# A change to a kernel

A Trainium2 kernel in raw Bass. Each change is traced through the code before it is run; then its result is given, and at the end why.

## The inputs

From the reference program:

~~~python
D_MODEL = 1024
BATCH = 1
SEQ = 512
DEPTH = 2
CHUNK = 64
NORM_EPS = 1e-6
CONV_K = 4
D_FF = 2816
N_MOD = 9
GDN_HEADS = 4
GDN_DK = 128
GDN_DV = 128
GDN_WIDTH = GDN_HEADS * GDN_DV
GDN_CONV_CH = 2 * GDN_HEADS * GDN_DK + GDN_WIDTH
MLA_HEADS = 4
MLA_Q_RANK = 384
MLA_KV_RANK = 256
MLA_NOPE = 128
MLA_ROPE = 64
MLA_DV = 128
MLA_WIDTH = MLA_HEADS * MLA_DV
ROPE_THETA = 10000.0
Q_BLOCK = 128
MIX_WIDTH = GDN_WIDTH + MLA_WIDTH
EVEN_SPLITS = (GDN_CONV_CH, GDN_WIDTH, GDN_HEADS, GDN_HEADS, MLA_Q_RANK, MLA_KV_RANK, MLA_ROPE)
EVEN_IN = GDN_CONV_CH + GDN_WIDTH + 2 * GDN_HEADS + MLA_Q_RANK + MLA_KV_RANK + MLA_ROPE
SSD_D_INNER = 2 * D_MODEL
SSD_HEADDIM = 64
SSD_HEADS = SSD_D_INNER // SSD_HEADDIM
SSD_GROUPS = 4
SSD_STATE = 128
SSD_CONV_CH = SSD_D_INNER + 2 * SSD_GROUPS * SSD_STATE
ODD_SPLITS = (SSD_D_INNER, SSD_CONV_CH, SSD_HEADS)
ODD_IN = SSD_D_INNER + SSD_CONV_CH + SSD_HEADS
N_EVEN = (DEPTH + 1) // 2
N_ODD = DEPTH // 2
~~~

The reference program's inputs, by name, type and shape:

~~~text
x: float32 [1, 512, 1024]
c: float32 [1, 1024]
positions: int32 [1, 512]
ada_w: float32 [2, 1024, 9216]
ada_b: float32 [2, 9216]
norm_g: float32 [2, 3, 1024]
ffn_w1: float32 [2, 2, 1024, 2816]
ffn_w3: float32 [2, 2, 1024, 2816]
ffn_w2: float32 [2, 2, 2816, 1024]
ev_w_in: float32 [1, 1024, 2760]
gdn_conv_w: float32 [1, 4, 1536]
gdn_A_log: float32 [1, 4]
gdn_dt_bias: float32 [1, 4]
gdn_norm_g: float32 [1, 128]
mla_q_norm_g: float32 [1, 384]
mla_w_uq: float32 [1, 384, 4, 192]
mla_kv_norm_g: float32 [1, 256]
mla_w_ukv: float32 [1, 256, 4, 256]
ev_w_out: float32 [1, 1024, 1024]
ssd_w_in: float32 [1, 1024, 5152]
ssd_conv_w: float32 [1, 4, 3072]
ssd_conv_b: float32 [1, 3072]
ssd_A_log: float32 [1, 32]
ssd_dt_bias: float32 [1, 32]
ssd_D: float32 [1, 32]
ssd_norm_g: float32 [1, 2048]
ssd_w_out: float32 [1, 2048, 1024]
final_g: float32 [1024]
~~~

## The kernel

This version passes the check below. Parts that the changes do not touch are left out, as marked.

~~~python
from contextlib import ExitStack
import numpy as np
import concourse.bass as bass
from concourse import mybir
F32 = mybir.dt.float32
F32R = mybir.dt.float32r
BF16 = mybir.dt.bfloat16
I32 = mybir.dt.int32
U8 = mybir.dt.uint8
ALU = mybir.AluOpType
ACT = mybir.ActivationFunctionType
AX_X = mybir.AxisListType.X
P = 128
D = 1024
SEQ = 512
DEPTH = 2
D_FF = 2816
EPS = 1e-6
KT = D // P
FT = D_FF // P
CH = 128
NB = SEQ // CH
HEADS = 4
GDN_TILES = 3 * HEADS
EV_FIRST = 1 + 3 + 2 + 1
EV_TILES = EV_FIRST + GDN_TILES + HEADS
MLA_RANKS = (384, 256)
SSD_H = 32
SSD_G = 4
SSD_XT = 16
SSD_CONV = SSD_XT + 2 * SSD_G
OD_TILES = 1 + SSD_CONV + SSD_XT
RAW, HL = 4, 2
BIG_NEG = -3.0e38
LEVELS = [1, 2, 4, 8, 16, 32, 64]
PI = float(np.float32(3.1415925))
ROUND = 12582912.0
# ... lines 38 to 54 left out
ADA_COLS = 384
ADA_G = 3 * D // ADA_COLS
ADA_SLOTS = KT * ADA_COLS // SEQ
ADA_NORM = -(-2 * D // ADA_COLS)
ADA_AT = {"down0": (8, 4), "down1": (24, 2), "down2": (32, 4)}
# ... lines 60 to 65 left out
NVEC = _c
# ... lines 67 to 69 left out
MIDS = 44
NT0 = MIDS - KT
class Tally:
    def __init__(self, sem, n=0):
        self.sem, self.n, self.k = sem, n, 0
    def inc(self, ins):
        ins.then_inc(self.sem, 1)
        self.n = self.n + 1
        self.k += 1
    def enter(self, i, per):
        self.base, self.per, self.k0 = self.n, per, self.k
        self.n = self.base + i * per
    def leave(self, count):
        assert self.k - self.k0 == self.per, (self.k - self.k0, self.per)
        self.n = self.base + count * self.per
def one(ap):
    return ap.rearrange("p a n -> p (a n)")
def build(nc, src, out, dbg):
    ctx = ExitStack()
    with ctx:
        def sb(name, shape, dt=F32):
            return ctx.enter_context(nc.sbuf_tensor(name, shape, dt))
        def sem(name):
            return ctx.enter_context(nc.semaphore(name))
        with nc.sbuf_tensor("h_f", [P, 16, SEQ], F32) as h_f:
            pass
        with nc.sbuf_tensor("ada_w_sb", [P, 2, KT, ADA_COLS], F32) as ada_sb:
# ... lines 97 to 99 left out
        with nc.sbuf_tensor("mid_f", [P, MIDS, SEQ], F32) as mid:
            pass
        mid_hi = sb("mid_hi", [P, FT, SEQ], F32R)
        mid_lo = sb("mid_lo", [P, FT, SEQ], F32R)
        x = sb("x_sb", [P, KT, SEQ])
        raw = sb("weight_raw", [P, RAW, 11 * P])
        whi = sb("weight_hi", [P, HL, 11 * P], F32R)
        wlo = sb("weight_lo", [P, HL, 11 * P], F32R)
        ada_acc = sb("ada_acc", [P, 2, ADA_COLS])
        tmp = sb("tmp", [P, 2, SEQ])
        gate_s = sb("gate_s", [P, 2, SEQ])
        sq = sb("sq", [P, 2, SEQ])
        ssacc = sb("ssacc", [P, SEQ])
        rstd = sb("rstd", [P, SEQ])
        vec = sb("vec", [P, NVEC])
        mod = sb("mod", [P, 144])
        moda = sb("moda", [P, 48])
        cact = sb("cact", [P, KT])
        ident = sb("ident", [P, P])
        ones = sb("ones", [P, P])
        tri = sb("tri", [P, P])
        rot = sb("rot", [P, P])
        ident_b = sb("ident_b", [P, P], BF16)
        neg_b = sb("neg_b", [P, P], BF16)
        pos_b = sb("pos_b", [P, P], BF16)
        lvl = sb("lvl", [P, 2 * len(LEVELS), P], U8)
        qmask = sb("qmask", [P, P])
        pos = sb("pos", [P, SEQ], I32)
        small = sb("small", [P, 10, P])
        cols = sb("cols", [P, 16])
        hstate = sb("hstate", [P, NB - 1, SEQ])
        epsc = sb("epsc", [P, 4])
        pick = sb("pick", [96, 32], BF16)
        ps = [ctx.enter_context(nc.psum_tensor(f"bank{i}", [P, SEQ], F32)) for i in range(8)]
        const_in = sem("const_in"); vec_in = sem("vec_in"); x_in = sem("x_in"); stored = sem("stored"); dbg_out = sem("dbg_out")
        raw_full = [sem(f"raw_full{i}") for i in range(RAW)]
        hi_done = sem("weight_hi_done"); lo_done = sem("weight_lo_done")
        unit_done = sem("unit_done"); act_hi = sem("act_weight_hi")
        ada_full = [sem("ada_full0"), sem("ada_full1")]
        ada_first_full = [sem(f"ada_first_full{g}") for g in range(ADA_G)]
        ada_done = sem("ada_acc_done"); mod_sum = sem("mod_summed")
        consts = sem("consts_ready"); cact_done = sem("cact_done")
        x_ready = sem("x_ready"); sq_done = sem("sq_done"); ss_add = sem("ss_add"); ss_sum = sem("ss_summed")
        rstd_ready = sem("rstd_ready"); ln_ready = sem("ln_ready")
        ht_ready = sem("h_scaled"); hhi_done = sem("h_hi_done"); hlo_done = sem("h_lo_done")
        silu_done = sem("silu_done"); prod_done = sem("prod_done")
        midhi_done = sem("mid_hi_done"); midlo_done = sem("mid_lo_done")
        dve_step = sem("dve_step"); act_step = sem("act_step")
        out_ready = sem("out_ready")
        S = {}
        def named(*names):
            for n in names:
                S[n] = sem(n)
        named("evin_free", "evsilu", "z_silu", "gate_a", "l2sq", "l2ln", "l2sum", "l2r", "l2done", "ba_t", "ba_sb", "ba_e", "g_done",
              "gc_ps", "gc_sb", "gcrow_ps", "gcrow_sb", "glast_ps", "gcols", "gcols2",
# ... lines 155 to 165 left out
        def vcol(name, i=0):
            return vec[:, VEC[name] + i:VEC[name] + i + 1]
        block = ctx.enter_context(nc.Block())
        def used(u):
            return u + 1 + HL
        def x_at(n, m):
            return KT * n + m + 1
        def ss_at(n, m):
            return KT * n + m + 1 + 2
        def gd(name):
            i = ["beta", "g", "gc", "nbeta", "nbe", "ke", "egl", "ngc", "eg", "glast", "z", "t0", "t1", "t2", "t3",
                 "t4", "t5"].index(name)
            return small[:, i // 8, (i % 8) * 16:(i % 8) * 16 + 16]
        def sd(name):
            return small[:, ["dt", "da", "acs", "nacs", "de", "cd", "t0", "t1", "t2", "t3"].index(name), :]
# ... lines 181 to 183 left out
        lvl_in = h_f[:, 12:16, :].rearrange("p a n -> p (a n)")[:, 0:2 * len(LEVELS) * P].bitcast(I32)
        def ada_first(g):
            slot = ADA_SLOTS * g if g <= ADA_NORM else 16
            return mid[:, slot:slot + ADA_SLOTS, :].rearrange("p a n -> p (a n)").rearrange("p (k n) -> p k n", k=KT)
        def norm_t(kt):
            return mid[:, NT0 + kt, :]
        def xde_at(q):
            return rstd[:, :] if q % 2 == 0 else acc_flat
        def hst(g, b):
            return h_f[:, 8 + 3 * (g % 2) + b - 1, :]
        def xtok(g, b):
            return h_f[:, 4 * (g % 2) + b, :]
        def g_at(h):
            return gate_s[:, h % 4, :] if h % 4 < 2 else h_f[:, 12 + h % 4, :]
# ... lines 198 to 204 left out
        def aux_bank(n):
            return ps[3 if n % 2 == 0 else 7]
        def state_no(g, b):
            return 3 * g + b
        def chunk(b):
            return slice(b * CH, (b + 1) * CH)
        NQ = len(LEVELS) * HEADS
        inv_seq = [(lv, h) for lv in range(len(LEVELS)) for h in range(HEADS)]
        def lat_hi(q):
            return mid_hi[:, LAT_HI + q, :]
        def lat_lo(q):
            return mid_lo[:, CQ0 + q - FT, :]
        sine, cosine, rope_t = hstate[:, 0, :], hstate[:, 1, :], hstate[:, 2, :]
        att_seq = [(h, b) for h in range(HEADS) for b in range(NB)]
        NA = len(att_seq)
        PIECES = [(kind, b) for b in range(NB) for kind in ("old", "new", "out") if b or kind != "old"]
# ... lines 221 to 223 left out
        def pj_ready(t):
            u, v = PHASES["uq"][0], PHASES["ukv"][0]
            if t < 6:
                return (unit_done, used(u + t // 2)) if t % 2 else (S["pj_ps"], t // 2 + 1)
            if t < 10:
                return (unit_done, used(v)) if t == 9 else (S["pj_ps"], t - 6 + 4)
            return (unit_done, used(v + 1)) if t == 13 else (S["pj_ps"], t - 10 + 7)
        @block.sync
        def _(sp):
            def unit(u, w_ap, nk):
                u0, di = u
                s = u0 % RAW
                sp.wait_ge(lo_done, u0 + di + 1)
                sp.dma_start(raw[:, s, 0:nk * P], w_ap).then_inc(raw_full[s], 16)
            def run(name, w, f=None, extra=None):
                u0, n, nk = PHASES[name]
                n4 = n // 4 if n >= 8 else 0
                def at(j):
                    a = w[f] if f is not None else w
                    return a[bass.ds(j, 1), :, :].rearrange("a p n -> (a p) n")
                if n4:
                    with sp.Fori(0, n4) as i:
                        for j in range(4):
                            unit((u0 + j, i * 4), at(i * 4 + j), nk)
# ... lines 248 to 251 left out
            def ada(g0, gi):
                sp.wait_ge(ada_done, g0 + gi + 1)
                sp.dma_start(ada_sb[:, g0 % 2, :, :],
                             src["ada"][bass.ds(g0 + gi, 1), :, :].rearrange("a p (k n) -> (a p) k n", k=KT)
                             ).then_inc(ada_full[g0 % 2], 16)
            def ada_extra(name):
                g0, per = ADA_AT[name]
                u0 = PHASES[name][0]
                def extra(i, j):
                    if j == 1:
                        sp.wait_ge(unit_done, used(u0 - 1))
                    if j in (1, 3):
                        h = per // 2
                        for q in range(h):
                            ada(g0 + (j // 2) * h + q, i * per)
                return extra
            def ada_start(g):
                sp.dma_start(ada_first(g), src["ada"][g].rearrange("p (k n) -> p k n", k=KT)).then_inc(ada_first_full[g], 16)
            for g in range(ADA_NORM):
                ada_start(g)
            u0, n, nk = PHASES["up0"]
            for j in range(4):
                sp.dma_start(raw[:, j, 0:nk * P], src["up"][0, j]).then_inc(raw_full[j], 16)
            sp.wait_ge(ada_done, ADA_NORM + 2)
            sp.wait_ge(hlo_done, KT)
            for g in range(ADA_NORM, ADA_G):
                ada_start(g)
            with sp.Fori(1, n // 4) as i:
                for j in range(4):
                    unit((u0 + j, i * 4), src["up"][0][bass.ds(i * 4 + j, 1), :, :].rearrange("a p n -> (a p) n"), nk)
            run("down0", src["down"], 0, ada_extra("down0"))
            run("ev_in", src["ev_in"])
            run("uq", src["uq"])
            run("ukv", src["ukv"])
            run("ev_out", src["ev_out"])
            run("up1", src["up"], 1)
            run("down1", src["down"], 1, ada_extra("down1"))
            run("up2", src["up"], 2)
            run("down2", src["down"], 2, ada_extra("down2"))
            run("od_in", src["od_in"])
            run("od_out", src["od_out"])
            run("up3", src["up"], 3)
            run("down3", src["down"], 3)
            for kt in range(KT):
                sp.wait_ge(out_ready, kt + 1)
                sp.dma_start(out[kt], mid[:, kt, :]).then_inc(stored, 16)
            sp.wait_ge(stored, 16 * KT)
        @block.gpsimd
        def _(pool):
            pool.sem_inc(lo_done, RAW)
            def unit(u0, di, nk, a0, p0):
                s, h = u0 % RAW, u0 % HL
                if a0 is None:
                    pool.wait_ge(raw_full[s], (u0 // RAW + 1) * 16 + di * (16 // RAW))
                    pool.wait_ge(unit_done, u0 + di + 1)
                    pool.tensor_tensor(whi[:, h, 0:nk * P], raw[:, s, 0:nk * P], ones[:, 0:1].to_broadcast([P, nk * P]),
                                       ALU.mult).then_inc(hi_done, 1)
                    pool.wait_ge(hi_done, p0 + di + 1)
                else:
                    pool.wait_ge(act_hi, a0 + di + 1)
                pool.tensor_tensor(wlo[:, h, 0:nk * P], raw[:, s, 0:nk * P], whi[:, h, 0:nk * P].bitcast(F32),
                                   ALU.subtract).then_inc(lo_done, 1)
            def ssd_core():
                pool.wait_ge(S["cb_sb"], SSD_G)
                def add(j):
                    g, t = divmod(j, 4)
                    pool.wait_ge(S["ysq"], j + 1)
                    if t:
                        if t > 1:
                            pool.wait_ge(S["yss"], 3 * g + t - 1)
                        acc = mid[:, SZ0 + 4 * g, :]
                        pool.tensor_tensor(acc, acc, mid[:, SZ0 + j, :], ALU.add).then_inc(S["yss"], 1)
                for j in range(SSD_XT):
                    for h in (2 * j, 2 * j + 1):
                        pool.wait_ge(S["L_sb"], h + 1)
                        if h >= 4:
                            pool.wait_ge(S["yd_ps"], h - 3)
                        pool.tensor_tensor(g_at(h), tmp[:, h % 2, :], mid[:, B0 + h // 8, :], ALU.mult).then_inc(S["G_sb"], 1)
                    if j >= 2:
                        add(j - 2)
                add(SSD_XT - 2)
                add(SSD_XT - 1)
            for name, (u0, n, nk) in PHASES.items():
                n4 = n // 4 if n >= 8 else 0
                a0, p0 = HI_AT[name]
                def at(j, di):
                    unit(u0 + j, di, nk, None if a0 is None else a0 + j, None if p0 is None else p0 + j)
                first = 0
                if name == "od_out":
                    at(0, 0)
                    at(1, 0)
                    ssd_core()
                    at(2, 0)
                    at(3, 0)
                    first = 1
                if n4:
                    with pool.Fori(first, n4) as i:
                        for j in range(4):
                            at(j, i * 4)
                for j in range(4 * n4, n):
                    at(j, 0)
        @block.tensor
        def _(pe):
            mm = pe.matmul
            pe.sem_inc(unit_done, HL)
            pe.sem_inc(mod_sum, 2)
            pe.wait_ge(consts, 1)
            def split_ready(u0, di):
                pe.wait_ge(lo_done, u0 + di + 1 + RAW)
            def passes(bank, u0, k, hi, lo, start, stop, w_at=None):
                s = u0 % HL
                c = slice(k * P, (k + 1) * P) if w_at is None else w_at
                mm(bank, wlo[:, s, c], hi, start=start, stop=False)
                mm(bank, whi[:, s, c], lo, start=False, stop=False)
                return mm(bank, whi[:, s, c], hi, start=False, stop=stop)
            def first_pair(u0, n):
                for w in range(2):
                    split_ready(u0 + w, 0)
                for k in range(KT):
                    c = slice(k * P, (k + 1) * P)
                    pe.wait_ge(hhi_done, KT * n + k + 1)
                    for w in range(2):
# ... lines 374 to 380 left out
            def ffn_up(f):
                u0, n, nk = PHASES[f"up{f}"]
                q0 = FT * f
                def body(i, first):
                    for t in range(2):
                        pe.wait_ge(prod_done, q0 + i * 2 + t + 1)
                        if first and t == 0:
                            first_pair(u0, {0: 0, 1: 2, 2: 3, 3: 5}[f])
                            continue
                        for w in range(2):
                            uu = u0 + 2 * t + w
                            split_ready(uu, i * 4)
                            for k in range(KT):
                                last = passes(ps[2 * t + w][:, :], uu, k, h_hi[:, k, :], h_lo[:, k, :], k == 0, k == KT - 1)
                            last.then_inc(unit_done, 1)
                body(0, True)
                with pe.Fori(1, n // 4) as i:
                    body(i, False)
            def mod_group(g0, gi):
                pe.wait_ge(ada_done, g0 + gi + 1 + 2)
                for c in range(3):
                    last = mm(ps[6][:, bass.ds(3 * g0 + c + gi * 3, 1)],
                              ada_acc[:, g0 % 2, c * P:(c + 1) * P], ones[:, 0:1], start=True, stop=True)
                last.then_inc(mod_sum, 1)
            def ffn_down(f):
                name = f"down{f}"
                u0, n, nk = PHASES[name]
                nv = {0: 1, 1: 3, 2: 4, 3: 6}[f]
                def body(i, first):
                    for t in range(2):
                        pe.wait_ge(x_ready, x_at(nv, 0) + i * 2 + t - 2)
                        for w in range(2):
                            uu = u0 + 2 * t + w
                            split_ready(uu, i * 4)
                            if first and t == 0:
                                pe.wait_ge(midlo_done, FT * f + 11 * (w + 1))
                            for k in range(11):
                                kk = 11 * w + k
                                last = passes(ps[4 + t][:, :], uu, k, mid_hi[:, kk, :], mid_lo[:, kk, :], kk == 0, kk == 21)
                            last.then_inc(unit_done, 1)
                        if name in ADA_AT:
                            g0, per = ADA_AT[name]
                            for q in range(per // 2):
                                mod_group(g0 + t * (per // 2) + q, i * per)
                body(0, True)
                with pe.Fori(1, n // 4) as i:
                    body(i, False)
            def norm_sum(n):
                pe.wait_ge(ss_add, ss_at(n, KT - 1))
                mm(ps[7][:, :], ones[:, :], ssacc[:, :], start=True, stop=True).then_inc(ss_sum, 1)
            for m in range(KT):
                pe.wait_ge(sq_done, m + 1)
                mm(ps[7][:, :], ones[:, :], sq[:, m % 2, :], start=m == 0, stop=m == KT - 1).then_inc(ss_add, 1)
            for g in range(ADA_NORM):
                mod_group(g, 0)
            ffn_up(0)
            for g in range(ADA_NORM, ADA_G):
                mod_group(g, 0)
            ffn_down(0)
            norm_sum(1)
            u0, n, nk = PHASES["ev_in"]
            def proj_tile(u0, j, di, bank, free, freed):
                pe.wait_ge(free, freed + di + 1)
                split_ready(u0 + j, di)
                for k in range(KT):
                    last = passes(ps[bank][:, :], u0 + j, k, h_hi[:, k, :], h_lo[:, k, :], k == 0, k == KT - 1)
                last.then_inc(unit_done, 1)
            def latent_sum(a, nt):
                for t in range(nt):
                    q = 3 * a + t
                    pe.wait_ge(S["rsq"], q + 1)
                    if q >= 3:
                        pe.wait_ge(S["rln"], 1)
                    mm(ps[6][:, :], ones[:, :], sq[:, q % 2, :], start=t == 0, stop=t == nt - 1).then_inc(S["rsum"], 1)
            pe.wait_ge(S["evin_free"], 2)
            first_pair(u0, 1)
# ... lines 457 to 460 left out
            for b in range(NB):
                last = pe.transpose(ps[7][:, 8 * b:8 * b + 8], rows[0:8, b * CH:(b + 1) * CH], ident[0:8, 0:8])
            last.then_inc(S["ba_t"], 1)
            latent_sum(1, 2)
# ... lines 465 to 467 left out
            def l2_sums(t0):
                for t in range(t0, t0 + 4):
                    pe.wait_ge(S["l2sq"], t + 1)
                    if t >= 4:
                        pe.wait_ge(S["l2ln"], t - 3)
                    mm(ps[4 + t % 4][:, :], ones[:, :], mid[:, L2 + t, :], start=True, stop=True).then_inc(S["l2sum"], 1)
            pe.wait_ge(S["g_done"], 1)
            mm(ps[4][:, 0:16], tri[:, :], gd("g"), start=True, stop=True).then_inc(S["gc_ps"], 1)
            for k in range(HEADS):
                j = EV_FIRST + GDN_TILES + k
# ... lines 478 to 494 left out
            def pj_bank():
                if tile >= 4:
                    pe.wait_ge(S["pj_free"], tile - 3)
                else:
                    pe.wait_ge(S["l2ln"], 5 + tile)
                return ps[4 + tile % 4][:, :]
# ... lines 501 to 536 left out
            for h in range(HEADS):
# ... lines 538 to 561 left out
                if h < 3:
                    if h:
                        pe.wait_ge(S["rope"], h)
                    mm(ps[7][:, :], rot[:, :], mid[:, (QPE0, QPE0 + 1, KPE)[h], :], start=True, stop=True).then_inc(S["rot_ps"], 1)
            pe.wait_ge(S["hd_free"], 4 * HEADS)
            pe.wait_ge(S["hd_exp"], 3 * HEADS)
            def inv_y(q):
                lv, h = inv_seq[q]
                pe.wait_ge(S["inv_up"], q + 1)
                if q >= 2:
                    pe.wait_ge(S["y_sb"], q - 1)
                for b in range(NB):
                    tok = chunk(b)
                    last = mm(ps[q % 2][:, tok], h_f[:, 0 + h, tok], mid[:, MT0 + h, tok], start=True, stop=True)
                last.then_inc(S["y_ps"], 1)
# ... lines 577 to 596 left out
            def scan_piece(kind, b):
# ... lines 598 to 621 left out
                elif kind == "sums":
                    for h in (b, b + 1):
                        pe.wait_ge(S["osq"], h + 1)
                        if h >= 2:
                            pe.wait_ge(S["oln"], h - 1)
                        mm(ps[h % 2][:, :], ones[:, :], mid[:, Q0 + h, :], start=True, stop=True).then_inc(S["osum"], 1)
            def att_scores(q):
                h, b = att_seq[q]
                nk = (b + 1) * CH
                tok = chunk(b)
                half = slice(64 * (h % 2), 64 * (h % 2) + 64)
                if q >= 2:
                    pe.wait_ge(S["sc_exp"], q - 1)
                bank = ps[2 + q % 2][:, 0:nk]
                mm(bank, mid[:, QN0 + h, tok], mid[:, KN0 + h, 0:nk], start=True, stop=False)
                mm(bank, mid[half, QPE0 + h // 2, tok], mid[half, KPE, 0:nk], start=False, stop=True).then_inc(S["sc_ps"], 1)
            def att_turn(q):
                h, b = att_seq[q]
                pe.wait_ge(S["sc_norm"], q + 1)
                if q >= 2:
                    pe.wait_ge(S["pt_sb"], q - 1)
                for kb in range(b + 1):
                    last = pe.transpose(ps[4 + q % 2][:, chunk(kb)], probs[q % 2][:, chunk(kb)], ident[:, :])
                last.then_inc(S["pt_ps"], 1)
            def att_values(q):
                h, b = att_seq[q]
                pe.wait_ge(S["pt_sb"], q + 1)
                if b == 0 and h >= 2:
                    pe.wait_ge(S["av_lo"], h - 1)
                for kb in range(b + 1):
                    last = mm(ps[6 + h % 2][:, chunk(b)], mid[:, VM0 + kb, h * P:(h + 1) * P], probs_t[q % 2][:, chunk(kb)],
                              start=kb == 0, stop=kb == b)
                last.then_inc(S["av_ps"], 1)
# ... lines 655 to 691 left out
            def before_core(k):
                if k == 1:
                    pe.wait_ge(S["da_sb"], 1)
                    mm(ps[5][:, 0:P], tri[:, :], sd("da"), start=True, stop=True).then_inc(S["acs_ps"], 1)
                elif k == 2:
                    pe.wait_ge(S["acs_sb"], 1)
# ... lines 698 to 701 left out
                    last.then_inc(S["acr_ps"], 1)
                    mm(ps[7][:, 0:P], ident[:, P - 1:P].to_broadcast([P, P]), sd("acs"), start=True, stop=True).then_inc(S["acl_ps"], 1)
                elif 4 <= k < 4 + NB - 1:
                    b = k - 4
# ... lines 706 to 732 left out
            def ssd_L(h):
                if h >= 2:
                    pe.wait_ge(S["L_sb"], h - 1)
                mm(ps[h % 2][:, :], pick[:, h:h + 1].to_broadcast([96, P]), decay_rows, start=True, stop=False)
                mm(ps[h % 2][:, :], ident_b[:, :], neg_b[:, :].unsqueeze(1).to_broadcast([P, NB, P]), start=False, stop=True
                   ).then_inc(S["L_ps"], 1)
            def ssd_E(j):
                if j:
                    pe.wait_ge(S["E_sb"], j)
                if j % 4 == 0 and j > 4:
                    pe.wait_ge(S["yln"], j // 4 - 1)
                for par in range(2):
                    last = mm(ps[2][64 * par:64 * par + 64, CH:SEQ], pick[:, 2 * j + par:2 * j + par + 1].to_broadcast([96, 64]),
                              decay_rows[:, CH:SEQ], start=True, stop=True)
                last.then_inc(S["E_ps"], 1)
            def aux(n):
                kind, g, b = aux_all[n]
                if n >= 2:
                    pe.wait_ge(S["aux_sb"], n - 1)
                if kind == "tok":
                    for t in range(4):
                        last = pe.transpose(aux_bank(n)[:, t * P:(t + 1) * P], mid[:, 4 * g + t, chunk(b)], ident[:, :])
                else:
                    pe.wait_ge(S["xde"], state_no(g, b) + 1)
                    last = mm(aux_bank(n)[:, :], mid[:, MIDS - 4 + b, g * P:(g + 1) * P], xde_at(state_no(g, b)), start=True, stop=True)
                last.then_inc(S["aux_ps"], 1)
# ... lines 759 to 776 left out
            def group_sum(g):
                pe.wait_ge(S["yss"], 3 * g + 3)
                pe.wait_ge(S["E_sb"], min(4 * g + 8, SSD_XT))
                mm(ps[2][:, :], ones[:, :], mid[:, SZ0 + 4 * g, :], start=True, stop=True).then_inc(S["ysum"], 1)
            ssd_L(0)
            ssd_L(1)
# ... lines 783 to 806 left out
                    split_ready(uu, 0)
                    for k in range(8):
                        kk = 8 * w + k
                        if m == 0:
                            pe.wait_ge(S["ylo"], kk + 1)
                        last = passes(ps[4 + m % 2][:, :], uu, k, mid_hi[:, kk, :], mid_lo[:, kk, :], kk == 0, kk == 15)
                    last.then_inc(unit_done, 1)
            norm_sum(5)
            ffn_up(3)
            ffn_down(3)
            norm_sum(6)
        @block.scalar
        def _(act):
            fn = act.activation
            step = Tally(act_step)
            act.dma_start(vec[:, :], src["vec"]).then_inc(vec_in, 16)
            for d, a in ((ident[:, :], src["ident"]), (ones[:, :], src["ones"]),
                         (tri[:, :], src["tri"]), (rot[:, :], src["rot"]), (qmask[:, :], src["qmask"]),
                         (tmp[:, 0, 0:P], src["neg"]), (tmp[:, 0, P:2 * P], src["pos_mask"]),
                         (lvl_in, src["lvl"])):
                act.dma_start(d, a).then_inc(const_in, 16)
            act.dma_start(pos[:, :], src["positions"].to_broadcast([P, SEQ])).then_inc(const_in, 16)
            for kt in range(KT):
                act.dma_start(x[:, kt, :], src["x"][kt]).then_inc(x_in, 16)
            act.wait_ge(vec_in, 16)
            fn(cact[:, :], vec[:, VEC["c"]:VEC["c"] + KT], ACT.Silu).then_inc(cact_done, 1)
            act.wait_ge(x_in, 16 * KT)
            def squares(n, m, dm):
                act.wait_ge(x_ready, x_at(n, m) + dm)
                act.wait_ge(ss_add, KT * n + m + 1 + dm)
                fn(sq[:, m % 2, :], x[:, bass.ds(m + dm, 1), :].rearrange("p a n -> p (a n)"), ACT.Square
                   ).then_inc(sq_done, 1)
            def inv_root(dst, bank, n_mean, read, ready, count):
                fn(dst, bank, ACT.Ln, bias=epsc[:, 0:1], scale=1.0 / n_mean).then_inc(read, 1)
                act.wait_ge(read, count)
                fn(dst, dst, ACT.Exp, scale=-0.5).then_inc(ready, 1)
            def norm(n):
                if n:
                    act.wait_ge(ss_sum, n)
                else:
                    act.wait_ge(ss_add, ss_at(0, KT - 1))
                inv_root(rstd[:, :], ps[7][:, :], D, ln_ready, rstd_ready, n + 1)
                if n < 6:
                    for kt in range(KT):
                        act.wait_ge(ht_ready, KT * n + kt + 1)
                        fn(h_hi[:, kt, :], norm_t(kt), ACT.Identity,
                           bias=mod[:, 24 * n + kt:24 * n + kt + 1]).then_inc(hhi_done, 1)
            def weight_hi(name, j, di=0):
                u0, n, nk = PHASES[name]
                s = (u0 + j) % RAW
                act.wait_ge(raw_full[s], ((u0 + j) // RAW + 1) * 16 + di * (16 // RAW))
                act.wait_ge(unit_done, u0 + j + di + 1)
                act.copy(whi[:, (u0 + j) % HL, 0:nk * P], raw[:, s, 0:nk * P]).then_inc(act_hi, 1)
            def ffn_up(f):
                name = f"up{f}"
                u0, n, nk = PHASES[name]
                q0 = FT * f
                def body(i, ahead):
                    for t in range(2):
                        ahead(i, t, 0)
                        act.wait_ge(unit_done, used(u0 + 2 * t) + i * 4)
                        act.wait_ge(prod_done, q0 + t + 1 + i * 2)
                        fn(gate_s[:, t, :], ps[2 * t][:, :], ACT.Silu).then_inc(silu_done, 1)
                        ahead(i, t, 1)
                        act.wait_ge(prod_done, q0 + t + 3 + i * 2)
                        act.copy(one(mid_hi[:, bass.ds(i * 2 + t, 1), :]), tmp[:, t, :]).then_inc(midhi_done, 1)
                with act.Fori(0, n // 4 - 1) as i:
                    body(i, lambda i, t, w: weight_hi(name, 2 * t + w + 2, i * 4))
                last = n // 4 - 1
                body(last, lambda i, t, w: weight_hi(name, n - 2 + w) if t == 0 else weight_hi(f"down{f}", w))
            def first_hi(following, w):
                if following:
                    weight_hi(following, w)
            def ffn_down(f, nv, following):
                name = f"down{f}"
                with act.Fori(0, KT // 2 - 1) as i:
                    for t in range(2):
                        weight_hi(name, 2 * t + 2, i * 4)
                        weight_hi(name, 2 * t + 3, i * 4)
                        squares(nv, t, i * 2)
                weight_hi(name, 14)
                weight_hi(name, 15)
                squares(nv, KT - 2, 0)
                first_hi(following, 0)
                squares(nv, KT - 1, 0)
                first_hi(following, 1)
# ... lines 893 to 918 left out
            fn(gd("t2"), gd("t0"), ACT.Exp, scale=-1.0).then_inc(S["gate_a"], 1)
            fn(cols[:, 0:4], vec[:, VEC["g_alog"]:VEC["g_alog"] + 4], ACT.Exp).then_inc(S["gate_a"], 1)
            with act.Fori(0, 3) as i:
                for j in range(4):
# ... lines 923 to 928 left out
            for t in range(8):
                act.wait_ge(S["l2sum"], t + 1)
                fn(mid[:, L2 + t, :], ps[4 + t % 4][:, :], ACT.Ln, bias=epsc[:, 0:1]).then_inc(S["l2ln"], 1)
            for t in range(8):
                act.wait_ge(S["l2ln"], t + 1)
                fn(mid[:, L2 + t, :], mid[:, L2 + t, :], ACT.Exp, scale=-0.5,
                   bias=epsc[:, 1:2] if t < HEADS else epsc[:, 2:3]).then_inc(S["l2r"], 1)
            act.wait_ge(S["gcols"], 1)
            fn(gd("ke"), gd("t0"), ACT.Exp).then_inc(S["gate_a"], 1)
# ... lines 938 to 944 left out
            for h in range(HEADS):
# ... lines 946 to 955 left out
                last.then_inc(S["hd_exp"], 1)
                fn(tmp[:, h % 2, :], ps[2][:, :], ACT.Exp).then_inc(S["hd_exp"], 1)
            for q in range(NQ):
                act.wait_ge(S["y_ps"], q + 1)
                act.copy(h_f[:, 8 + q % HEADS, :], ps[q % 2][:, :]).then_inc(S["y_sb"], 1)
            scale = float((P + 64) ** -0.5)
            def scan_piece(kind, b):
                if kind == "new":
                    act.wait_ge(S["vn_ps"], b + 1)
                    if b:
                        act.wait_ge(S["o_ps"], b)
                    act.copy(tmp[:, 1, :], ps[0][:, :]).then_inc(S["vn_sb"], 1)
                elif kind == "out":
                    act.wait_ge(S["o_ps"], b + 1)
# ... lines 970 to 975 left out
                elif kind == "sums":
                    for h in (b, b + 1):
                        act.wait_ge(S["osum"], h + 1)
                        fn(mid[:, K0 + h, :], ps[h % 2][:, :], ACT.Ln, bias=epsc[:, 0:1], scale=1.0 / P).then_inc(S["oln"], 1)
                    if b:
                        for h in range(HEADS):
# ... lines 982 to 1027 left out
            fn(sd("t2"), sd("t1"), ACT.Exp, scale=-1.0).then_inc(S["dt_a"], 1)
            fn(sd("t3")[:, 0:SSD_H], vec[:, VEC["s_alog"]:VEC["s_alog"] + SSD_H], ACT.Exp).then_inc(S["dt_a"], 1)
            for k in range(SSD_XT):
                n_odd = 1 + SSD_CONV + k
# ... lines 1032 to 1041 left out
            def ssd_L(h):
                act.wait_ge(S["L_ps"], h + 1)
                if h >= 2:
                    act.wait_ge(S["G_sb"], h - 1)
                for b in range(NB):
                    c = SSD_H * b + h
                    last = fn(tmp[:, h % 2, chunk(b)], ps[h % 2][:, chunk(b)], ACT.Exp, bias=sd("nacs")[:, c:c + 1])
                last.then_inc(S["L_sb"], 1)
            def ssd_E(j):
                act.wait_ge(S["E_ps"], j + 1)
                if j >= 2:
                    act.wait_ge(S["y_done"], j - 1)
                fn(sq[:, j % 2, CH:SEQ], ps[2][:, CH:SEQ], ACT.Exp).then_inc(S["E_sb"], 1)
            def ssd_square(j):
                act.wait_ge(S["y_done"], j + 1)
                fn(mid[:, SZ0 + j, :], mid[:, j, :], ACT.Square).then_inc(S["ysq"], 1)
            def group_root(g):
                act.wait_ge(S["ysum"], g + 1)
                inv_root(mid[:, SZ0 + 4 * g + 1, :], ps[2][:, :], 4 * P, S["yln"], S["yrr"], g + 1)
# ... lines 1061 to 1082 left out
            first_hi("up3", 1)
            norm(5)
            ffn_up(3)
            ffn_down(3, 6, None)
            norm(6)
        @block.vector
        def _(dve):
            tt, ts, stt = dve.tensor_tensor, dve.tensor_scalar, dve.scalar_tensor_tensor
            step = Tally(dve_step)
            def own(ins):
                step.inc(ins)
                dve.wait_ge(step.sem, step.n)
            for sm, k in ((x_ready, KT), (ada_done, 2), (ss_add, 2), (prod_done, 2), (S["evin_free"], 4),
                          (S["odin_free"], 4)):
                dve.sem_inc(sm, k)
            dve.memset(epsc[:, 0:1], EPS)
            dve.memset(epsc[:, 1:2], float(-0.5 * np.log(128.0)))
            dve.memset(epsc[:, 2:3], 0.0)
            dve.wait_ge(const_in, 16 * 9)
            dve.tensor_copy(ident_b[:, :], ident[:, :])
            dve.tensor_copy(neg_b[:, :], tmp[:, 0, 0:P])
            dve.tensor_copy(pos_b[:, :], tmp[:, 0, P:2 * P])
            dve.tensor_copy(lvl[:, :, :].rearrange("p a n -> p (a n)"), lvl_in)
            own(tt(hstate[0:96, 0, 0:32], ident[0:96, 0:32], ident[0:96, 32:64], ALU.add))
            own(tt(pick[:, :], hstate[0:96, 0, 0:32], ident[0:96, 64:96], ALU.add))
            own(dve.memset(ssacc[:, :], 0.0))
            dve.sem_inc(consts, 1)
            def add_square(n, m, dm):
                dve.wait_ge(sq_done, KT * n + m + 1 + dm)
                dve.wait_ge(ss_add, KT * n + m + 2 + dm)
                tt(ssacc[:, :], ssacc[:, :], sq[:, m % 2, :], ALU.add).then_inc(ss_add, 1)
            def ada_group(g0, gi):
                s = g0 % 2
                if g0 < ADA_G:
                    dve.wait_ge(ada_first_full[g0], 16)
                    w = ada_first(g0)
                else:
                    dve.wait_ge(ada_full[s], 16 * ((g0 - ADA_G) // 2 + 1) + gi * 8)
                    w = ada_sb[:, s, :, :]
                dve.wait_ge(mod_sum, g0 + 1 + gi)
                acc = ada_acc[:, s, :]
                own(ts(acc, w[:, 0, :], cact[:, 0:1], None, ALU.mult))
                for k in range(1, KT):
                    ins = stt(out=acc, in0=w[:, k, :], scalar=cact[:, k:k + 1], in1=acc, op0=ALU.mult, op1=ALU.add)
                    if k < KT - 1:
                        own(ins)
                ins.then_inc(ada_done, 1)
            def take_mod(s, last):
                dve.wait_ge(mod_sum, ADA_G * (last + 1) + 2)
                c = slice(24 * s, 24 * s + 24)
                b0 = VEC["ada_b"] + 24 * s
                own(tt(mod[:, c], ps[6][:, c], vec[:, b0:b0 + 24], ALU.add))
                g0 = VEC["norm_g"] + KT * s
                own(stt(out=moda[:, KT * s:KT * s + KT], in0=mod[:, 24 * s + 8:24 * s + 16], scalar=1.0,
                        in1=vec[:, g0:g0 + KT], op0=ALU.add, op1=ALU.mult))
                if s not in (0, 1, 4):
                    g = mod[:, 24 * s + 16:24 * s + 24]
                    own(ts(g, g, 0.5, None, ALU.mult))
            def residual(nv, bank, m, dm):
                xm = one(x[:, bass.ds(m + dm, 1), :])
                g0 = 24 * (nv - 1) + 16 + m
                stt(out=xm, in0=bank, scalar=mod[:, bass.ds(g0 + dm, 1)], in1=xm, op0=ALU.mult, op1=ALU.add
                    ).then_inc(x_ready, 1)
# ... lines 1146 to 1159 left out
            def ffn_up(f, between=()):
                u0, n, nk = PHASES[f"up{f}"]
                q0 = FT * f
                def body(i):
                    for t in range(2):
                        dve.wait_ge(silu_done, q0 + t + 1 + i * 2)
                        dve.wait_ge(unit_done, used(u0 + 2 * t + 1) + i * 4)
                        tt(tmp[:, t, :], gate_s[:, t, :], ps[2 * t + 1][:, :], ALU.mult).then_inc(prod_done, 1)
                        dve.wait_ge(midhi_done, q0 + t + 1 + i * 2)
                        k = bass.ds(i * 2 + t, 1)
                        tt(one(mid_lo[:, k, :]), tmp[:, t, :], one(mid_hi[:, k, :]).bitcast(F32), ALU.subtract
                           ).then_inc(midlo_done, 1)
                        dve.wait_ge(midlo_done, q0 + t + 1 + i * 2)
                for i, work in enumerate(between):
                    body(i)
                    work()
                with dve.Fori(len(between), n // 4) as i:
                    body(i)
            def ffn_down(f):
                name = f"down{f}"
                u0 = PHASES[name][0]
                nv = {0: 1, 1: 3, 2: 4, 3: 6}[f]
                if nv > 1:
                    dve.wait_ge(ss_sum, nv - 1)
                own(dve.memset(ssacc[:, :], 0.0))
                g0, per = ADA_AT.get(name, (0, 0))
                with dve.Fori(0, KT // 2) as i:
                    step.enter(i, per * (KT - 1))
                    for t in range(2):
                        for q in range(per // 2):
                            ada_group(g0 + t * (per // 2) + q, i * per)
                        dve.wait_ge(unit_done, used(u0 + 2 * t + 1) + i * 4)
                        residual(nv, ps[4 + t][:, :], t, i * 2)
                        add_square(nv, t, i * 2)
                    step.leave(KT // 2)
                made = {"down0": (1, 2), "down1": (3,), "down2": (4, 5)}.get(name, ())
                for s in made:
                    take_mod(s, made[-1])
            def conv(bank, t, tile, w, n_tiles, bias):
                def tap(j):
                    return vec[:, bass.ds(VEC[w] + j * n_tiles + tile, 1)]
                own(ts(t, bank, tap(3), None if bias is None else vec[:, bass.ds(VEC[bias] + tile, 1)],
                       ALU.mult, ALU.add) if bias is not None else ts(t, bank, tap(3), None, ALU.mult))
                for j in (2, 1, 0):
                    d = 3 - j
                    ins = stt(out=t[:, d:SEQ], in0=bank[:, 0:SEQ - d], scalar=tap(j), in1=t[:, d:SEQ],
                              op0=ALU.mult, op1=ALU.add)
                    if j:
                        own(ins)
                return ins
            def split_rows(bank, n, done):
                part = [slice(r, r + n) for r in (0, 32, 64)]
                own(dve.memset(decay_rows, 0.0))
                for r in part:
                    own(dve.tensor_copy(decay_rows[r, :], bank[r, :]))
                for r in part[1:]:
                    own(tt(sq[r, 0, :], bank[r, :], decay_rows[r, :], ALU.subtract))
                    own(dve.tensor_copy(decay_rows[r, :], sq[r, 0, :]))
                r = part[2]
                own(tt(sq[r, 0, :], sq[r, 0, :], decay_rows[r, :], ALU.subtract))
                dve.tensor_copy(decay_rows[r, :], sq[r, 0, :]).then_inc(done, 1)
            def softplus(dst, z, u, a, b, c, m):
                own(ts(a, u, 2.0, None, ALU.add))
                own(dve.reciprocal(b, a))
                own(tt(a, u, b, ALU.mult))
                own(tt(b, a, a, ALU.mult))
                own(ts(c, b, 1.0 / 15, None, ALU.mult))
                for k in (13, 11, 9, 7, 5, 3):
                    own(stt(out=c, in0=c, scalar=1.0 / k, in1=b, op0=ALU.add, op1=ALU.mult))
                own(stt(out=c, in0=c, scalar=1.0, in1=a, op0=ALU.add, op1=ALU.mult))
                own(ts(m, z, 0.0, None, ALU.max))
                own(stt(out=dst, in0=c, scalar=2.0, in1=m, op0=ALU.mult, op1=ALU.add))
            dve.wait_ge(cact_done, 1)
            dve.wait_ge(vec_in, 16)
            for g in range(ADA_NORM):
                ada_group(g, 0)
            dve.wait_ge(mod_sum, ADA_NORM + 2)
            own(tt(mod[:, 0:16], ps[6][:, 0:16], vec[:, VEC["ada_b"]:VEC["ada_b"] + 16], ALU.add))
            own(stt(out=moda[:, 0:KT], in0=mod[:, 8:16], scalar=1.0, in1=vec[:, VEC["norm_g"]:VEC["norm_g"] + KT],
                    op0=ALU.add, op1=ALU.mult))
            norm(0)
            ang, k = rope_t, mid[:, MIDS - 1, :]
            c1 = 6.28125
            c2 = 4059.0 / 2097152
            c3 = 2 * np.pi - c1 - c2
            def trig(a):
                if a == 0:
                    own(dve.tensor_copy(ang, pos[:, :]))
                    own(ts(ang, ang, vcol("inv_freq"), None, ALU.mult))
                r = (sine, cosine)[a]
                own(ts(k, ang, float(1 / (2 * np.pi)), 0.25 * a, ALU.mult, ALU.add))
                own(ts(k, k, ROUND, None, ALU.add))
                own(ts(k, k, ROUND, None, ALU.subtract))
                own(stt(out=r, in0=k, scalar=-c1, in1=ang, op0=ALU.mult, op1=ALU.add))
                own(stt(out=r, in0=k, scalar=-c2, in1=r, op0=ALU.mult, op1=ALU.add))
                own(stt(out=r, in0=k, scalar=float(-c3), in1=r, op0=ALU.mult, op1=ALU.add))
                own(ts(r, r, float(np.pi / 2) * a, None, ALU.add))
                ts(r, r, PI, -PI, ALU.min, ALU.max).then_inc(S["trig_d"], 1)
            ffn_up(0, [lambda: trig(0), lambda: trig(1), lambda: ada_group(ADA_NORM, 0), lambda: ada_group(ADA_NORM + 1, 0)])
            dve.wait_ge(mod_sum, ADA_G + 2)
            own(tt(mod[:, 16:24], ps[6][:, 16:24], vec[:, VEC["ada_b"] + 16:VEC["ada_b"] + 24], ALU.add))
            own(ts(mod[:, 16:24], mod[:, 16:24], 0.5, None, ALU.mult))
            ffn_down(0)
# ... lines 1263 to 1281 left out
            def g4(ap):
                return ap.rearrange("p (b n) -> p b n", n=HEADS)
            def per_head(ap, n=HEADS):
                return ap.unsqueeze(1).to_broadcast([P, NB, n])
# ... lines 1286 to 1350 left out
            def blocks(ap):
                return ap.rearrange("p (b n) -> p b n", b=NB)
# ... lines 1353 to 1455 left out
            def s32(ap):
                return ap.rearrange("p (b n) -> p b n", n=SSD_H)
# ... lines 1458 to 1474 left out
            def heads8(ap):
                return ap.rearrange("p (r n) -> p r n", r=8)
            def by_head(ap):
                return ap.unsqueeze(2).to_broadcast([P, 8, 64])
            def xde(n):
                kind, g, b = aux_all[n]
                if kind == "state":
                    q, c = state_no(g, b), 32 * b + 8 * g
                    if q >= 2:
                        dve.wait_ge(S["aux_ps"], aux_all.index(("state", (q - 2) // 3, (q - 2) % 3)) + 1)
                    tt(heads8(xde_at(q)), heads8(xtok(g, b)), by_head(sd("de")[:, c:c + 8]), ALU.mult).then_inc(S["xde"], 1)
# ... lines 1486 to 1527 left out
            def y_low(q):
                dve.wait_ge(S["yhi"], q + 1)
                tt(mid_lo[:, q, :], h_f[:, q, :], mid_hi[:, q, :].bitcast(F32), ALU.subtract).then_inc(S["ylo"], 1)
# ... lines 1531 to 1549 left out
def kernel(**inputs):
    import concourse.bacc as bacc
    from concourse.bass_utils import run_bass_kernel_spmd as run
    def tiles(w):
        k, m = w.shape
        return np.ascontiguousarray(w.reshape(k // P, P, m // P, P).transpose(2, 1, 0, 3)).reshape(m // P, P, k)
    def cols(v):
        return v.reshape(-1, P).T
    def everywhere(v):
        return np.broadcast_to(v.reshape(1, -1), (P, v.size))
# ... lines 1560 to 1580 left out
    vec = np.concatenate([
        cols(a["c"]), cols(a["ada_b"]), cols(a["norm_g"]), cols(a["final_g"]), cols(a["gdn_conv_w"]), cols(a["gdn_norm_g"]),
        cols(a["mla_q_norm_g"]), cols(a["mla_kv_norm_g"]), cols(a["ssd_conv_w"]), cols(a["ssd_conv_b"]),
        cols(np.repeat(a["ssd_D"][0], 64)), cols(a["ssd_norm_g"]), everywhere(a["gdn_A_log"]), everywhere(a["gdn_dt_bias"]),
        everywhere(a["ssd_A_log"]), everywhere(a["ssd_dt_bias"]), freq[i % 32].reshape(P, 1)], 1)
    assert vec.shape[1] == NVEC
    rot = np.zeros((P, P), f32)
# ... lines 1588 to 1592 left out
    lvl = []
# ... lines 1594 to 1610 left out
    src = {k[3:]: nc.dram_tensor(k, v.shape, mybir.dt.from_np(v.dtype), kind="ExternalInput").ap() for k, v in arrays.items()}
    out = nc.dram_tensor("out", (KT, P, SEQ), F32, kind="ExternalOutput").ap()
# ... lines 1613 to 1616 left out
~~~

## The check

Each version is built for the chip and then run in the instruction-level simulator with its race detector on. The run must end, and the outputs must be finite and agree with the reference within bounds. A version can fail by a data race, a semaphore race, a deadlock, NaN or inf, wrong values, a read of memory that it has not written, or a refusal by the build. The simulator fills memory that was never written with NaN and refuses most reads of bytes that still belong to an earlier tile.

## Change 1, to the kernel above

~~~diff
--- before.py
+++ after.py
@@ -131,7 +131,7 @@
         epsc = sb("epsc", [P, 4])
         pick = sb("pick", [96, 32], BF16)
         ps = [ctx.enter_context(nc.psum_tensor(f"bank{i}", [P, SEQ], F32)) for i in range(8)]
-        const_in = sem("const_in"); vec_in = sem("vec_in"); x_in = sem("x_in"); stored = sem("stored"); dbg_out = sem("dbg_out")
+        const_in = sem("const_in"); vec_in = sem("vec_in"); ones_in = sem("ones_in"); x_in = sem("x_in"); stored = sem("stored"); dbg_out = sem("dbg_out")
         raw_full = [sem(f"raw_full{i}") for i in range(RAW)]
         hi_done = sem("weight_hi_done"); lo_done = sem("weight_lo_done")
         unit_done = sem("unit_done"); act_hi = sem("act_weight_hi")
@@ -267,6 +267,8 @@
                 return extra
             def ada_start(g):
                 sp.dma_start(ada_first(g), src["ada"][g].rearrange("p (k n) -> p k n", k=KT)).then_inc(ada_first_full[g], 16)
+            sp.dma_start(vec[:, :], src["vec"]).then_inc(vec_in, 16)
+            sp.dma_start(ones[:, :], src["ones"]).then_inc(ones_in, 16)
             for g in range(ADA_NORM):
                 ada_start(g)
             u0, n, nk = PHASES["up0"]
@@ -298,6 +300,7 @@
             sp.wait_ge(stored, 16 * KT)
         @block.gpsimd
         def _(pool):
+            pool.wait_ge(ones_in, 16)
             pool.sem_inc(lo_done, RAW)
             def unit(u0, di, nk, a0, p0):
                 s, h = u0 % RAW, u0 % HL
@@ -355,7 +358,7 @@
             mm = pe.matmul
             pe.sem_inc(unit_done, HL)
             pe.sem_inc(mod_sum, 2)
-            pe.wait_ge(consts, 1)
+            pe.wait_ge(ones_in, 16)
             def split_ready(u0, di):
                 pe.wait_ge(lo_done, u0 + di + 1 + RAW)
             def passes(bank, u0, k, hi, lo, start, stop, w_at=None):
@@ -434,6 +437,7 @@
             for g in range(ADA_NORM):
                 mod_group(g, 0)
             ffn_up(0)
+            pe.wait_ge(consts, 1)
             for g in range(ADA_NORM, ADA_G):
                 mod_group(g, 0)
             ffn_down(0)
@@ -819,15 +823,12 @@
         def _(act):
             fn = act.activation
             step = Tally(act_step)
-            act.dma_start(vec[:, :], src["vec"]).then_inc(vec_in, 16)
-            for d, a in ((ident[:, :], src["ident"]), (ones[:, :], src["ones"]),
-                         (tri[:, :], src["tri"]), (rot[:, :], src["rot"]), (qmask[:, :], src["qmask"]),
-                         (tmp[:, 0, 0:P], src["neg"]), (tmp[:, 0, P:2 * P], src["pos_mask"]),
-                         (lvl_in, src["lvl"])):
-                act.dma_start(d, a).then_inc(const_in, 16)
-            act.dma_start(pos[:, :], src["positions"].to_broadcast([P, SEQ])).then_inc(const_in, 16)
             for kt in range(KT):
                 act.dma_start(x[:, kt, :], src["x"][kt]).then_inc(x_in, 16)
+            for d, a in ((ident[:, :], src["ident"]), (tri[:, :], src["tri"]), (rot[:, :], src["rot"]), (qmask[:, :], src["qmask"]),
+                         (tmp[:, 0, 0:P], src["neg"]), (tmp[:, 0, P:2 * P], src["pos_mask"]), (lvl_in, src["lvl"]),
+                         (pos[:, :], src["positions"].to_broadcast([P, SEQ]))):
+                act.dma_start(d, a).then_inc(const_in, 16)
             act.wait_ge(vec_in, 16)
             fn(cact[:, :], vec[:, VEC["c"]:VEC["c"] + KT], ACT.Silu).then_inc(cact_done, 1)
             act.wait_ge(x_in, 16 * KT)
@@ -1098,15 +1099,6 @@
             dve.memset(epsc[:, 0:1], EPS)
             dve.memset(epsc[:, 1:2], float(-0.5 * np.log(128.0)))
             dve.memset(epsc[:, 2:3], 0.0)
-            dve.wait_ge(const_in, 16 * 9)
-            dve.tensor_copy(ident_b[:, :], ident[:, :])
-            dve.tensor_copy(neg_b[:, :], tmp[:, 0, 0:P])
-            dve.tensor_copy(pos_b[:, :], tmp[:, 0, P:2 * P])
-            dve.tensor_copy(lvl[:, :, :].rearrange("p a n -> p (a n)"), lvl_in)
-            own(tt(hstate[0:96, 0, 0:32], ident[0:96, 0:32], ident[0:96, 32:64], ALU.add))
-            own(tt(pick[:, :], hstate[0:96, 0, 0:32], ident[0:96, 64:96], ALU.add))
-            own(dve.memset(ssacc[:, :], 0.0))
-            dve.sem_inc(consts, 1)
             def add_square(n, m, dm):
                 dve.wait_ge(sq_done, KT * n + m + 1 + dm)
                 dve.wait_ge(ss_add, KT * n + m + 2 + dm)
@@ -1233,6 +1225,15 @@
             dve.wait_ge(vec_in, 16)
             for g in range(ADA_NORM):
                 ada_group(g, 0)
+            dve.wait_ge(const_in, 16 * 8)
+            dve.tensor_copy(ident_b[:, :], ident[:, :])
+            dve.tensor_copy(neg_b[:, :], tmp[:, 0, 0:P])
+            dve.tensor_copy(pos_b[:, :], tmp[:, 0, P:2 * P])
+            dve.tensor_copy(lvl[:, :, :].rearrange("p a n -> p (a n)"), lvl_in)
+            own(tt(hstate[0:96, 0, 0:32], ident[0:96, 0:32], ident[0:96, 32:64], ALU.add))
+            own(tt(pick[:, :], hstate[0:96, 0, 0:32], ident[0:96, 64:96], ALU.add))
+            own(dve.memset(ssacc[:, :], 0.0))
+            dve.sem_inc(consts, 1)
             dve.wait_ge(mod_sum, ADA_NORM + 2)
             own(tt(mod[:, 0:16], ps[6][:, 0:16], vec[:, VEC["ada_b"]:VEC["ada_b"] + 16], ALU.add))
             own(stt(out=moda[:, 0:KT], in0=mod[:, 8:16], scalar=1.0, in1=vec[:, VEC["norm_g"]:VEC["norm_g"] + KT],
~~~

### Trace

1. The diff, hunk by hunk.
 - Semaphores: `ones_in` is added.
 - sync: DMAs of `vec` (`vec_in`) and `ones` (`ones_in`) are put ahead of the ada loads.
 - gpsimd: `ones_in` ≥ 16 is awaited before `sem_inc(lo_done, RAW)`.
 - tensor, start: `wait_ge(consts, 1)` becomes `wait_ge(ones_in, 16)`.
 - tensor, after `ffn_up(0)`: `wait_ge(consts, 1)` is inserted.
 - scalar: the `vec` and `ones` DMAs leave; the `x` loads come first, then eight constants on `const_in`.
 - vector: the block from `const_in` to `sem_inc(consts, 1)` leaves its place after the three `epsc` memsets.
 - vector: the block returns after the six first `ada_group` calls, with `16 * 8`.

2. Counts on the DMA semaphores. The `const_in` list is ident, tri, rot, qmask, neg, pos_mask, lvl and pos: eight DMAs, 128 in all, and the wait asks 128. `vec_in` and `ones_in` each have one DMA and are awaited at 16. `x_in` has eight DMAs and a wait for 128. The Trainium skill's DMA page says that only the full count means all data landed, and every wait is for the full count.

3. Who reads `ones` before its load lands? gpsimd multiplies by `ones[:, 0:1]` in `unit`, after its new wait. tensor uses `ones[:, :]` in the first eight matmuls into `ps[7]` and `ones[:, 0:1]` in `mod_group`, both after its wait. In the printed vector startup nothing reads `ones`. This closes.

4. Who reads `vec`? scalar waits for `vec_in` before the Silu into `cact`. vector waits for `cact_done` and `vec_in` before the ada groups. The only earlier vector work is the `epsc` memsets and `sem_inc`s.

5. Does the moved block still precede the overwriting of its sources? `neg` and `pos_mask` sit in `tmp[:, 0]`, which vector next writes in `ffn_up(0)`, after the block. `lvl_in` lies in `h_f` slots 12 to 15. Their overlay with `h_hi` and `h_lo` is in unprinted lines, but scalar's `h_hi` writes wait for `ht_ready`, which vector's `norm(0)` raises after the block. `hstate[0:96, 0, 0:32]` is rewritten by `trig`, also after it. `ssacc` is cleared by the block, and its first accumulation is in `ffn_down(0)`. `pos` is read by `trig(0)`, after `const_in`.

6. Do tensor's matmuls before the moved wait need ident or tri? The squares sum, the six `mod_group`s and the printed part of `ffn_up(0)` use `ones`, `sq`, `ada_acc`, `h_hi`, `h_lo` and weights. `first_pair` is partly unprinted, but its printed lines wait on weights and `h_hi`. Later users follow `consts`.

7. Is there a cycle? vector's ada group 0 waits for `ada_first_full[0]` and `mod_sum` ≥ 1; tensor gives 2 at the start. Group 2 waits for `mod_sum` ≥ 3, which tensor raises after group 0. tensor first does eight square sums, which need `sq_done` from scalar; scalar needs `x_ready` ≥ 1 to 8, given by vector's `sem_inc(x_ready, 8)` at the start, and `ss_add` ≥ m + 1. None of these waits needs `consts`. At the later wait, `consts` was raised before `norm(0)`, which `ffn_up(0)` needs. No cycle.

8. Can `ss_add` be met by differing increments, now that tensor is not behind vector's `sem_inc(ss_add, 2)`? Scalar's `squares(0, 0, 0)` waits for `ss_add` ≥ 1. tensor cannot increment before `sq_done` ≥ 1, which that square raises. So the first wait can only be met by vector's 2. For m = 2 the wait is ≥ 3, meaning 2 plus tensor's first; for m = 7 it is ≥ 8, meaning 2 plus six. The order stays fixed.
 `prod_done`, `ada_done` and `x_ready` have vector as sole incrementer in this stretch. `unit_done` and `mod_sum` are tensor's own.

9. The removed early wait on `consts` also carried orders. Before the change, vector's path was memset of `epsc`, then the block with its `own` waits, then `sem_inc(consts, 1)`; tensor waited on it, and everything tensor signalled stood behind those writes. Which reader depended on that? scalar's `inv_root` reads `bias=epsc[:, 0:1]` in its Ln.
 For n = 0 the printed wait is `act.wait_ge(ss_add, ss_at(0, KT - 1))`, that is 0 + 7 + 1 + 2 = 10.

10. Does 10 on `ss_add` now imply the memset? The contributions are 2 from vector's `dve.sem_inc(sm, k)` loop, which is written before `dve.memset(epsc[:, 0:1], EPS)`, and 8 from tensor. tensor's eight wait for `ones_in` (a DMA) and `sq_done` (scalar). scalar's squares wait for `x_in` (DMAs), `x_ready` ≥ 1 to 8 (8 given by the same loop, before the memset) and `ss_add`. So every link back to vector ends at an increment issued ahead of the memsets.

11. Could another scalar wait cover it? The printed startup waits are `vec_in` and `x_in`, both DMAs on sync and scalar queues, neither of which waits on vector. `ht_ready` is awaited only after `inv_root`, and vector cannot raise it before `rstd_ready` in any useful order. Unprinted scalar lines stand between the definitions and later work, so a wait there cannot be seen; none of the printed hunks adds one. The memsets themselves carry no `then_inc`.
 The Trainium skill's overview says engines run in parallel and are ordered only through semaphores. The write of `epsc[:, 0:1]` on vector and its read by the Ln on scalar are therefore unordered. In time the memset would finish long before the `x` loads, so the value is likely right, yet a detector of unordered accesses reports it.

12. Other readers formerly covered: `epsc[:, 1:2]` and `epsc[:, 2:3]` are read in the l2 phase, after many signals from vector. `ssacc` is read by tensor in `norm_sum(1)` after vector's additions. Only the first Ln is exposed.

13. Weighing. Counts, sources, lifetimes and cycles hold. The fault is the lost chain memset of `epsc` → `consts` → tensor → `ss_add` → scalar's first Ln, missing on every schedule by the printed lines. The forecast is a data race on `epsc` between vector and scalar at `norm(0)`; the remaining doubt is an unprinted wait.

Verdict before the run: it fails with a data race (chance of passing: 10 in 100).

### Result

The version failed with a data race.

~~~text
RaceCondition: Single-core race (core 0)
READ(epsc) without proper synchronization with prior op WRITE(epsc) which is DVE instruction #1, but this READ is only synchronized with DVE instructions through #0.
Prior Instruction I-8999 : DVE Memset out=[dt.float32@epsc_set:[[4, 128], [1, 1]]] mode=Const constant=897988541 
Current Instruction I-7330 : ACT Activation wait:S[ss_add]>=10 out=[dt.float32@rstd_set:[[512, 128], [1, 512]]] in=[dt.float32@bank7_set:[[512, 128], [1, 512]], dt.float32@epsc_set:[[4, 128], [1, 1]], 0.0009765625, 0] func=ActivationFunctionType.Ln  update:S[ln_ready]++1
~~~

## Trying a fix

Steps 9 to 11 found it: the prior WRITE, DVE instruction #1, is the `epsc[:, 0:1]` memset; the current READ is scalar's Ln at `ss_add` >= 10, synchronized only through #0. A repair must complete the memsets before vector's startup increments, which scalar's squares already await.

~~~diff
--- before.py
+++ after.py
@@ -1094,10 +1094,10 @@
                 step.inc(ins)
                 dve.wait_ge(step.sem, step.n)
+            dve.memset(epsc[:, 0:1], EPS)
+            dve.memset(epsc[:, 1:2], float(-0.5 * np.log(128.0)))
+            own(dve.memset(epsc[:, 2:3], 0.0))
             for sm, k in ((x_ready, KT), (ada_done, 2), (ss_add, 2), (prod_done, 2), (S["evin_free"], 4),
                           (S["odin_free"], 4)):
                 dve.sem_inc(sm, k)
-            dve.memset(epsc[:, 0:1], EPS)
-            dve.memset(epsc[:, 1:2], float(-0.5 * np.log(128.0)))
-            dve.memset(epsc[:, 2:3], 0.0)
             def add_square(n, m, dm):
                 dve.wait_ge(sq_done, KT * n + m + 1 + dm)
~~~

The third memset raises `dve_step`, vector waits for it, and only then come the increments of `x_ready` and `ss_add`. Scalar awaits both before its squares, so the Ln follows all three memsets. `own` adds one to a tally whose printed waits are relative, and the moved wait depends only on vector, so no cycle arises. The doubt is an absolute `dve_step` count in left-out lines, or another order lost with the early `consts` wait that this race hid. Chance of passing: 88 in 100.

The patched version passed the check.

The patched version passed the simulator's check and was not run on a chip. The run confirms that `own` on the third memset, placed ahead of the increments, closes the race, and no second fault showed. The patch cures it. It gives up the overlap of the memsets with the early increments: all six semaphores in that loop now wait for them, though one edge to scalar's first Ln would do. So the try's "must" is too strict: the memsets need not complete before the startup increments if another signal raised after them is awaited before that Ln.

## Why change 1 failed

The rule comes from the message, and the Trainium skill's overview agrees: engines are ordered only through semaphores, so a count orders a read after a write only if an increment that it needs comes after that write has completed.

In the passing kernel tensor waited for `consts` before its first matmul, and `consts` was raised after the memsets and several `own` waits, so its `ss_add` increments carried the order to scalar.

On a chip the memset has no wait before it, while the Ln follows eight `x` loads, squares and matmuls, and the skill's DMA page gives a DMA about 2 µs of fixed cost. Stale data is very unlikely, though nothing guarantees the order.

The trace in hindsight. Steps 9 and 10 decided the case, and they hold on the lost chain through `consts` and on 2 + 8 = 10. Step 9 overstates one point: tensor's `pe.sem_inc(unit_done, HL)` and `pe.sem_inc(mod_sum, 2)` stood ahead of its wait for `consts`, so not everything tensor signalled was behind the memsets, though its `ss_add` increments were. Step 5 on the `h_f` overlay, step 6 on `first_pair` and step 11 on unseen scalar waits rested on left-out lines. The failing run settles the last: no such wait covers the first Ln. The patched version's pass supports the closings on counts, lifetimes and deadlock, since it keeps those moves.

To carry over. When an engine's early wait on a setup semaphore is replaced by a narrower one, list every access that came before the old signal, small constants included, and trace whether each conflicting access on other engines that relied on it still has a semaphore path that starts after it. A count does not cover a write when every increment that it needs can happen without that write having completed.
